# A change to a kernel

A Trainium2 kernel in Tile. Each change is traced through the code before it is run; then its result is given, and at the end why.

## The inputs

From the reference program:

~~~python
D_MODEL = 2048
BATCH = 1
SEQ = 256
DEPTH = 2
N_META = 16
N_MIXERS = 2
N_RWKV = (DEPTH + 1) // 2
N_GLA = DEPTH // 2
D_FF = 4 * D_MODEL
NORM_EPS = 1e-6
RW_HEAD = 64
RW_HEADS = D_MODEL // RW_HEAD
RW_DECAY_LORA = 96
RW_AAA_LORA = 96
RW_MV_LORA = 64
RW_GATE_LORA = 256
RW_GN_EPS = 64e-5
GLA_HEADS = 4
GLA_DK = D_MODEL // 2
GLA_DV = D_MODEL
GLA_HK = GLA_DK // GLA_HEADS
GLA_HV = GLA_DV // GLA_HEADS
GLA_GATE_LORA = 16
GLA_TAU = 16.0
GLA_CHUNK = 64
GLA_HEAD_EPS = 1e-5
GLA_IN = 2 * GLA_DK + 2 * GLA_DV + GLA_GATE_LORA
kernel_name = 'meta_rwkv7_gla_sqrelu_hybrid'
_drawn_inputs = setup_inputs
def setup_inputs(seed: int = 0) -> dict:
    key = jax.random.key(seed)
    ks = iter(jax.random.split(key, 48))
    f32 = jnp.float32
    D = D_MODEL
    def nrm(shape, scale):
        return jax.random.normal(next(ks), shape, f32) * scale
    def unif(shape, lo, hi):
        return jax.random.uniform(next(ks), shape, f32, lo, hi)
    return {
        'x': nrm((BATCH, SEQ, D), 1.0),
        'meta': nrm((N_META, D), 1.0),
        'norm_mix': 1.0 + nrm((DEPTH, D), 0.05),
        'norm_mlp': 1.0 + nrm((DEPTH, D), 0.05),
        'norm_f': 1.0 + nrm((D,), 0.05),
        'mlp_w1': nrm((DEPTH, D, D_FF), D ** -0.5),
        'mlp_w2': nrm((DEPTH, D_FF, D), D_FF ** -0.5),
        'rw_mix': unif((N_RWKV, 6, D), 0.0, 1.0),
        'rw_w_rkv': nrm((N_RWKV, 3, D, D), D ** -0.5),
        'rw_w0': unif((N_RWKV, D), -6.0, -0.5),
        'rw_w1': nrm((N_RWKV, D, RW_DECAY_LORA), D ** -0.5),
        'rw_w2': nrm((N_RWKV, RW_DECAY_LORA, D), 0.5 * RW_DECAY_LORA ** -0.5),
        'rw_a0': nrm((N_RWKV, D), 0.1),
        'rw_a1': nrm((N_RWKV, D, RW_AAA_LORA), D ** -0.5),
        'rw_a2': nrm((N_RWKV, RW_AAA_LORA, D), RW_AAA_LORA ** -0.5),
        'rw_v0': nrm((N_RWKV - 1, D), 0.1),
        'rw_v1': nrm((N_RWKV - 1, D, RW_MV_LORA), D ** -0.5),
        'rw_v2': nrm((N_RWKV - 1, RW_MV_LORA, D), RW_MV_LORA ** -0.5),
        'rw_g1': nrm((N_RWKV, D, RW_GATE_LORA), D ** -0.5),
        'rw_g2': nrm((N_RWKV, RW_GATE_LORA, D), RW_GATE_LORA ** -0.5),
        'rw_k_k': 0.85 + nrm((N_RWKV, D), 0.05),
        'rw_k_a': 1.0 + nrm((N_RWKV, D), 0.05),
        'rw_r_k': nrm((N_RWKV, RW_HEADS, RW_HEAD), 0.1),
        'rw_ln_w': 1.0 + nrm((N_RWKV, D), 0.05),
        'rw_ln_b': nrm((N_RWKV, D), 0.01),
        'rw_w_o': nrm((N_RWKV, D, D), D ** -0.5),
        'gla_w_in': nrm((N_GLA, D, GLA_IN), D ** -0.5),
        'gla_w_a2': nrm((N_GLA, GLA_GATE_LORA, GLA_DK), GLA_GATE_LORA ** -0.5),
        'gla_b_a': nrm((N_GLA, GLA_DK), 0.1),
        'gla_gn_w': 1.0 + nrm((N_GLA, GLA_DV), 0.05),
        'gla_w_o': nrm((N_GLA, GLA_DV, D), GLA_DV ** -0.5),
    }
def setup_inputs(seed=0):
    import zlib
    import numpy as np
    out = dict(_drawn_inputs(seed))
    spreads = {}
    factors = {'rw_w1': 3.741, 'rw_w2': 3.787, 'rw_ln_b': 8.0, 'gla_b_a': 3.003, 'gla_gn_w': 3.212}
    for name, (base, spread) in spreads.items():
        noise = np.random.default_rng([zlib.crc32(name.encode()), seed]).standard_normal(out[name].shape)
        drawn = base * np.exp(spread * noise) if base else spread * noise
        out[name] = __import__('jax').numpy.asarray(drawn.astype(out[name].dtype))
    for name, factor in factors.items():
        out[name] = (out[name] * factor).astype(out[name].dtype)
    return out
~~~

## The kernel

This version passes the check below. Parts that the changes do not touch are left out, as marked.

~~~python
from contextlib import ExitStack
import numpy as np
import concourse.bass as bass
import concourse.tile as tile
from concourse import mybir
from concourse._compat import with_exitstack
F32 = mybir.dt.float32
F32R = mybir.dt.float32r
AF = mybir.ActivationFunctionType
ALU = mybir.AluOpType
AX = mybir.AxisListType
PSUM = bass.MemoryType.PSUM
DRAM = bass.MemoryType.DRAM
P = 128
D = 2048
KT = D // P
NMETA = 16
SEQ = 256
T = NMETA + SEQ
TQ = 320
FF = 4 * D
NHB = FF // D
HEAD = 64
NG = 4
C = 64
NC4 = 4
DECAY = float(np.exp(-0.5))
NORM_EPS = 1e-6
GN_EPS = 64e-5
HK = 256
HV = 512
GH = 4
TAU = 16.0
HEAD_EPS = 1e-5
VEC = ["norm_mix0", "norm_mix1", "norm_mlp0", "norm_mlp1", "norm_f", "mix0", "mix1", "mix2", "mix3",
       "mix4", "mix5", "w0", "a0", "k_k", "k_a", "r_k", "ln_w", "ln_b", "gn_w"]
VI = {n: i for i, n in enumerate(VEC)}
class Kern:
    def __init__(self, ctx, tc, ap):
        self.ctx, self.tc, self.nc, self.ap = ctx, tc, tc.nc, ap
        self.cp = ctx.enter_context(tc.tile_pool(name="cp", bufs=1))
        self.wp = ctx.enter_context(tc.tile_pool(name="wp", bufs=1))
        self.ps = ctx.enter_context(tc.tile_pool(name="ps", bufs=1, space=PSUM))
        self.dp = ctx.enter_context(tc.tile_pool(name="dp", bufs=1, space=DRAM))
        self.uid = 0
        self.hp = ctx.enter_context(tc.tile_pool(name="hp", bufs=1))
        self.xp = ctx.enter_context(tc.tile_pool(name="xp", bufs=1))
        self.raw_bufs, self.hi_bufs = 3, 2
        self.split_parts = 1
    def nm(self, s):
        self.uid += 1
        return f"{s}_{self.uid}"
    def t(self, pool, shape, tag, bufs=1, dt=F32):
        return pool.tile(shape, dt, tag=tag, bufs=bufs, name=self.nm(tag))
    def xs(self, pool):
        if pool is not self.xp:
            return [self.t(pool, [P, 2, T], "x", KT, F32R) for _ in range(KT)]
        pairs = [self.t(pool, [P, 4, T], "x", KT // 2, F32R) for _ in range(KT // 2)]
        return [p[:, 2 * i : 2 * i + 2] for p in pairs for i in range(2)]
    def pt(self, tag, bufs):
        return self.ps.tile([P, 512], F32, tag=tag, bufs=bufs, name=self.nm(tag))
    def pj(self):
        return self.pt("pj", 2)
    def pm(self):
        return self.pt("pm", 1)
    def ptr(self):
        return self.pt("pt", 2)
    def pry(self):
        return self.pt("pry", 1)
    def pu(self):
        return self.pt("pu", 2)
    def vec(self, name, j):
        c = VI[name] * KT + j
        return self.vecs[:, c : c + 1]
    def consts(self):
# ... lines 76 to 87 left out
        self.b_a = self.vecs[:, len(VEC) * KT :]
        self.omka = self.t(self.cp, [P, KT], "omka")
        c = VI["k_a"] * KT
        nc.vector.tensor_scalar(out=self.omka, in0=self.vecs[:, c : c + KT], scalar1=-1.0, scalar2=1.0,
                                op0=ALU.mult, op1=ALU.add)
        self.tiny = self.t(self.cp, [P, 1], "tiny")
# ... lines 94 to 99 left out
    def wload(self, src, prio=2000):
        nc = self.nc
        with self.tc.high_priority(offset=prio) if prio else ExitStack():
            raw = self.t(self.wp, [P, 1024], "raw", self.raw_bufs)
            w = src.shape[-1]
            nc.sync.dma_start(raw[:, :w], src)
            hi = self.t(self.wp, [P, 1024], "hi", self.hi_bufs, F32R)
            lo = self.t(self.wp, [P, 1024], "lo", self.hi_bufs, F32R)
            n = w // self.split_parts
            for i in range(self.split_parts):
                h = slice(i * n, i * n + n)
                nc.scalar.copy(hi[:, h], raw[:, h])
                nc.vector.tensor_tensor(out=lo[:, h], in0=raw[:, h], in1=hi[:, h].bitcast(F32), op=ALU.subtract)
        return hi, lo
    def mm3(self, out, hi, lo, ws, xh, xl, first, last):
        nc = self.nc
        nc.tensor.matmul(out, hi[:, ws], xh, start=first, stop=False)
        nc.tensor.matmul(out, hi[:, ws], xl, start=False, stop=False)
        nc.tensor.matmul(out, lo[:, ws], xh, start=False, stop=last)
    def mms(self, hi, lo, ops, first, last):
        nc = self.nc
        for i, p in [(i, p) for i in range(len(ops)) for p in (0, 1)] + [(i, 2) for i in range(len(ops))]:
            out, ws, x = ops[i]
            nc.tensor.matmul(out, (hi, hi, lo)[p][:, ws], x[:, p % 2], start=first(i) and p == 0, stop=last(i) and p == 2)
            yield
    def proj(self, srcs, x, n, off=0, bank=None):
        ps = bank() if bank else self.pj()
        nk = 8 * len(srcs)
        for i, s in enumerate(srcs):
            hi, lo = self.wload(s)
            ops = [(ps[:, :n], slice(j * P, (j + 1) * P), x[8 * i + j][:, :, off : off + n]) for j in range(8)]
            for _ in self.mms(hi, lo, ops, lambda j: i + j == 0, lambda j: 8 * i + j == nk - 1):
                pass
        return ps[:, :n]
    def projw(self, srcs, x, off=0):
        nc = self.nc
        ps = self.pj()
        wide = ps.rearrange("p (a t) -> p a t", a=2)
        nk = 8 * len(srcs)
        for i, s in enumerate(srcs):
            hi, lo = self.wload(s)
            for j in range(8):
                kt = 8 * i + j
                ws = slice(j * P, (j + 1) * P)
                nc.tensor.matmul(wide, hi[:, ws], x[kt][:, :, off : off + SEQ], start=kt == 0, stop=False)
                nc.tensor.matmul(ps[:, :SEQ], lo[:, ws], x[kt][:, 0, off : off + SEQ], start=False, stop=kt == nk - 1)
        return ps[:, :SEQ], ps[:, SEQ:]
    def joined(self, pool, halves):
        nc = self.nc
        a, b = halves
        c = self.t(pool, [P, SEQ], "cj", 2)
        nc.scalar.copy(c, b)
        nc.vector.tensor_tensor(out=c, in0=a, in1=c, op=ALU.add)
        return c
    def addto(self, h, halves):
        for a in halves:
            self.nc.vector.tensor_tensor(out=h, in0=a, in1=h, op=ALU.add)
    def proj32(self, srcs, x, n):
        nc = self.nc
        ps = self.pj()
        for i, s in enumerate(srcs):
            with self.tc.high_priority(offset=2000):
                raw = self.t(self.wp, [P, 1024], "raw", self.raw_bufs)
                nc.sync.dma_start(raw, s)
            for j in range(8):
                kt = 8 * i + j
                nc.tensor.matmul(ps[:, :n], raw[:, j * P : (j + 1) * P], x(kt), start=kt == 0, stop=kt == 8 * len(srcs) - 1)
        return ps[:, :n]
    def rstd_from(self, pool, ss, n, scale, eps, tag, bufs=1):
        nc = self.nc
        r = self.t(pool, [P, n], tag, bufs)
        nc.scalar.activation(r, ss, AF.Ln, scale=scale, bias=self.eps[eps])
        nc.scalar.activation(r, r, AF.Exp, scale=-0.5)
        return r
    def prep(self, tmp, kt, h, gname, xt, acc, n):
        nc = self.nc
        g = self.vec(gname, kt)
        nc.scalar.mul(xt[:, 0, :n], h, g)
        nc.vector.scalar_tensor_tensor(out=xt[:, 1, :n], in0=h, scalar=g, in1=xt[:, 0, :n].bitcast(F32),
                                       op0=ALU.mult, op1=ALU.subtract)
        self.sqacc(tmp, kt, h, acc, n)
    def sqacc(self, tmp, kt, h, acc, n, bufs=1):
        nc = self.nc
        if kt == 0:
            nc.scalar.activation(acc[:, :n], h, AF.Square)
        else:
            sq = self.t(tmp, [P, T], "sq", bufs)
            nc.scalar.activation(sq[:, :n], h, AF.Square)
            nc.vector.tensor_tensor(out=acc[:, :n], in0=acc[:, :n], in1=sq[:, :n], op=ALU.add)
    def accstd(self, pool, acc, n, tag="acc", bufs=1):
        ss = self.pm()
        self.nc.tensor.matmul(ss[:, :n], self.ones, acc[:, :n], start=True, stop=True)
        return self.rstd_from(pool, ss[:, :n], n, 1.0 / D, NORM_EPS, tag, bufs)
    def mlp(self, layer, x, rstd, hres, off, done):
        nc, tc, ap = self.nc, self.tc, self.ap
        n = T - off
        w1, w2 = ap[f"mlp_w1_{layer}"], ap[f"mlp_w2_{layer}"]
        with ExitStack() as es:
            hp = es.enter_context(tc.tile_pool(name=f"hid{layer}", bufs=1, side="right", reuse_waits="tile"))
            def up(b):
                hid = []
                for f in range(KT):
                    src = [w1[b * KT + f, i] for i in range(2)]
                    ps = self.joined(hp, self.projw(src, x)) if n == SEQ else self.proj(src, x, n)
                    z = self.t(hp, [P, T], "z", 2)[:, :n]
                    nc.vector.scalar_tensor_tensor(out=z, in0=ps, scalar=0.0, in1=rstd, op0=ALU.max, op1=ALU.mult)
# ... lines 206 to 212 left out
            def down(b, hid):
                for f in range(KT):
                    src = [w2[f, 2 * b + i] for i in range(2)]
                    self.addto(hres[:, f, off:], self.projw(src, hid) if n == SEQ else [self.proj(src, hid, n)])
                    if b == NHB - 1:
                        done(f)
# ... lines 219 to 224 left out
    def rwkv(self, done):
        nc, tc, ap = self.nc, self.tc, self.ap
        tt = lambda o, a, b, op=ALU.mult: nc.vector.tensor_tensor(out=o, in0=a, in1=b, op=op)
        outer = ExitStack()
        rp = outer.enter_context(tc.tile_pool(name="rw", bufs=1, reuse_waits="tile"))
# ... lines 230 to 232 left out
        rr = [self.t(rp, [P, T], f"r{i}") for i in range(KT)]
        WC = self.t(rp, [P, KT, NC4], "WC")
        early = ExitStack()
        ep = early.enter_context(tc.tile_pool(name="early", bufs=1, side="right", reuse_waits="tile"))
        early2 = ExitStack()
        e2 = early2.enter_context(tc.tile_pool(name="early2", bufs=1, side="right", reuse_waits="tile"))
# ... lines 239 to 249 left out
        for kt in range(0, KT, 2):
# ... lines 251 to 254 left out
        ss = self.pm()[:, :T]
# ... lines 256 to 258 left out
        def mixed(o, kt, i):
            nc.vector.scalar_tensor_tensor(out=o, in0=d[:, kt], scalar=self.vec(f"mix{i}", kt), in1=hnp[:, kt, 1:],
                                           op0=ALU.mult, op1=ALU.add)
        def hl(mt, xm):
            nc.scalar.copy(mt[:, 0], xm)
            tt(mt[:, 1], xm, mt[:, 0].bitcast(F32), ALU.subtract)
        def mix1(i, mt, kt):
            xm = self.t(e2, [P, T], "xm", 2)
            mixed(xm, kt, i)
            hl(mt, xm)
        def mix(i, pool):
            out = [self.t(pool, [P, 2, T], "x", KT, F32R) for _ in range(KT)]
            for kt in range(KT):
                mix1(i, out[kt], kt)
            return out
        def mix32(i, pool):
            x = [self.t(pool, [P, 2, T], "x", KT) for _ in range(KT // 2)]
            for kt in range(KT):
                mixed(x[kt // 2][:, kt % 2], kt, i)
            return lambda kt: x[kt // 2][:, kt % 2]
        wr, wk, wv = (ap[f"w_rkv{i}"] for i in range(3))
        lw = ap["lora1"]
        pair = lambda w, f: [w[f, 0], w[f, 1]]
        NR = KT // 2
# ... lines 283 to 288 left out
        for kt in range(KT):
# ... lines 290 to 295 left out
            hl(xr[kt], xm)
            hi, lo = self.wload(ap["w_r0"][kt], 0)
            for _ in self.mms(hi, lo, [(pss[f], slice(f * P, f * P + P), xr[kt]) for f in range(NR)],
                              lambda f: kt == 0, lambda f: kt == KT - 1):
                pass
        for kt in range(KT):
            tt(d[:, kt], hnp[:, kt, :T], hnp[:, kt, 1:], ALU.subtract)
        for f in range(NR):
            nc.scalar.copy(rr[f], pss[f])
        xw = mix32(1, ep)
        xa = mix32(4, ep)
        tc.keep_in_program_order(nc.scalar.preload_act_table_set("sigmoid_and_others"))
        for f in (NR, NR + 1):
            nc.scalar.copy(rr[f], self.proj(pair(wr, f), xr, T))
        low = self.t(self.hp, [P, KT * T], "hres", 1, F32R)
        tw, ta = (low[:, i * 2 * T : (i + 1) * 2 * T].rearrange("p (h t) -> p h t", h=2) for i in range(2))
        for x, i, fn in ((tw, 0, AF.Tanh), (ta, 1, AF.Copy)):
            v = self.t(ep, [P, T], "kk", 2)
            nc.scalar.activation(v, self.proj32(pair(lw, i), (xw, xa)[i], T), fn)
            hl(x, v)
        l2 = {}
        def low_rank(f):
            raw = self.t(e2, [P, 2 * P], "l2", 3)
            nc.sync.dma_start(raw, ap["lora2"][f])
            o = 4 * T + f % 6 * 4 * P
            hi, lo = (low[:, o + 2 * P * i : o + 2 * P * i + 2 * P] for i in range(2))
            nc.scalar.copy(hi, raw)
            tt(lo, raw, hi.bitcast(F32), ALU.subtract)
            l2[f] = hi, lo
        def lora(f):
            hi, lo = l2[f]
            st = self.t(ep, [P, 2, T], ("ca", "bk")[f % 2], 2)
            zw, za = self.pm(), self.pry()
            for z, x, i in ((zw, tw, 0), (za, ta, 1)):
                self.mm3(z[:, :T], hi, lo, slice(i * P, i * P + P), x[:, 0], x[:, 1], True, True)
            sg = self.t(ep, [P, T], "iW", 2)
            nc.scalar.activation(sg, zw[:, :T], AF.Sigmoid, bias=self.vec("w0", f))
            nc.scalar.activation(st[:, 1], za[:, :T], AF.Sigmoid, bias=self.vec("a0", f))
            nc.vector.tensor_tensor_scan(out=st[:, 0], data0=m64, data1=sg, initial=0.0, op0=ALU.mult, op1=ALU.add)
            nc.sync.dma_start(cad[f], st.rearrange("p a t -> p (a t)"))
            if f + 4 < KT:
                low_rank(f + 4)
        for f in range(4):
            low_rank(f)
        xg = mix32(5, ep)
        for f in range(NR + 2, KT):
            nc.scalar.copy(rr[f], self.proj(pair(wr, f), xr, T))
            if f == NR + 2:
                for i in range(2):
                    nc.scalar.activation(gs[i], self.proj32(pair(lw, 2 + i), xg, T), AF.Sigmoid)
                xk = mix(2, ep)
            for i in range(3 if f < 14 else 2):
                lora(3 * (f - 10) + i if f < 14 else 12 + 2 * (f - 14) + i)
        hres = self.hres = self.t(self.hp, [P, KT, T], "hres")
        tc.keep_in_program_order(nc.scalar.preload_act_table_set("natural_log_exp_and_others"))
        five = lambda x: x[:, :TQ].rearrange("p (c t) -> p c t", c=5)
        bks, ars = ([self.t(ep, [P, 5, 2, C], n, 2) for _ in range(2)] for n in ("bk", "ar"))
        kks, iWs = ([self.t(ep, [P, TQ], n, 2) for _ in range(2)] for n in ("kk", "iW"))
        kxs = [self.t(ep, [P, 2, TQ], "kx", 2) for _ in range(2)]
        Wfs = [self.t(ep, [P, TQ + 1], "W", 2) for _ in range(2)]
        for i in range(2):
            nc.gpsimd.memset(ars[i][:, 4], 0.0)
            for x in (kks[i], iWs[i]):
                nc.gpsimd.memset(x[:, T:], 0.0)
            nc.gpsimd.memset(kxs[i][:, :, T:], 0.0)
            nc.gpsimd.memset(Wfs[i][:, T + 1 :], 0.0)
            nc.gpsimd.memset(Wfs[i][:, 0:1], 1.0)
        left = ExitStack()
        slot = lambda tag, n: self.t(self.wp if tag in ("hi", "lo", "raw") else self.xp if tag == "x" else lp, [P, n], tag,
                                     dict(ring=3, hi=2, lo=2, raw=self.raw_bufs, x=KT // 2)[tag])
        order = [(c, g) for g in range(4) for c in range(2)] + [(c, g) for c in (2, 3) for g in range(4)]
        order += [(4, g) for g in range(4)]
        loaded = []
        def uload(c, g):
            t = slot("ring", 1024).rearrange("p (a f n) -> p a f n", a=2, f=4)
            for i, d in enumerate((bkd, ard)):
                nc.sync.dma_start(t[:, i], d[c][:, 4 * g : 4 * g + 4])
            return t
        def more():
            if order:
                loaded.append((uload(*order[0]), *order.pop(0)))
        def bsum(f):
            rk = self.pu()[:, :T]
            nc.tensor.matmul(rk, self.bones, rr[f], start=True, stop=True)
            nc.scalar.copy(rr[f], rk)
        cas = {}
        def caload(f):
            cas[f] = self.t(ep, [P, 2, T], "ca", 2)
            nc.sync.dma_start(cas[f].rearrange("p a t -> p (a t)"), cad[f])
        caload(0)
        for f in range(KT):
            if f + 1 < KT:
                caload(f + 1)
            r = rr[f]
            bk, ar, kk, iW, kx, Wf = (b[f % 2] for b in (bks, ars, kks, iWs, kxs, Wfs))
            W = Wf[:, 1:]
            ps = self.proj(pair(wk, f), xk, T, bank=self.ptr if f % 2 else None)
            ca = cas.pop(f)
            sq = self.t(ep, [P, T], "sq", 2)
            nc.scalar.activation(W[:, :T], ca[:, 0], AF.Exp, scale=-DECAY)
            nc.scalar.activation(iW[:, :T], ca[:, 0], AF.Exp, scale=DECAY)
            nc.scalar.mul(kk[:, :T], ps, self.vec("k_k", f))
            nc.scalar.activation(sq, kk[:, :T], AF.Square)
            kn = kx[:, 0, :T]
            nc.scalar.activation(kn, ca[:, 1], AF.Identity, scale=self.vec("k_a", f), bias=self.omka[:, f : f + 1])
            if f:
                bsum(f - 1)
            ss = self.pm()[:, :T]
            nc.tensor.matmul(ss, self.bones, sq, start=True, stop=True)
            nc.scalar.activation(sq, ss, AF.Ln, bias=self.tiny)
            nc.scalar.activation(sq, sq, AF.Exp, scale=-0.5)
            tt(kn, ps, kn)
            nc.vector.scalar_tensor_tensor(out=kk[:, :T], in0=sq, scalar=1e12, in1=kk[:, :T], op0=ALU.min, op1=ALU.mult)
            tt(ar[:, :, 0], five(kk), five(Wf))
            nc.scalar.copy(ar[:, :, 0, 0], kk[:, ::C])
            tt(kx[:, 1, :T], kk[:, :T], ca[:, 1])
            tt(bk.rearrange("p c s t -> p s c t"), kx.rearrange("p s (c t) -> p s c t", c=5),
               five(iW).unsqueeze(1).to_broadcast([P, 2, 5, C]))
            nc.sync.dma_start(bkd[:, :, f].rearrange("c p n -> p c n"), bk.rearrange("p c s t -> p c (s t)"))
            tt(ar[:, :4, 1], r[:, : 4 * C].rearrange("p (c t) -> p c t", c=4), W[:, : 4 * C].rearrange("p (c t) -> p c t", c=4))
            tt(ar[:, 4, 1, : T - 4 * C], r[:, 4 * C :], W[:, 4 * C : T])
            nc.sync.dma_start(ard[:, :, f].rearrange("c p n -> p c n"), ar.rearrange("p c s t -> p c (s t)"))
            nc.vector.scalar_tensor_tensor(out=r, in0=r, scalar=self.vec("r_k", f), in1=kn, op0=ALU.mult, op1=ALU.mult)
            nc.scalar.copy(WC[:, f], W[:, C - 1 : 4 * C : C])
            if f == 3:
                xv = self.xs(self.xp)
                for kt in range(KT):
                    mix1(3, xv[kt], kt)
                early2.close()
                lp = left.enter_context(tc.tile_pool(name="rec0", bufs=1, reuse_waits="tile"))
                AMs = [self.t(lp, [P, 32, P], "AM0")]
                more()
                more()
            if f == 8:
                more()
        bsum(KT - 1)
        early.close()
        rec = ExitStack()
        kp = rec.enter_context(tc.tile_pool(name="rec", bufs=1, side="right", reuse_waits="tile"))
        AM2, AM1, AM3 = (self.t(kp, [P, 32, P], f"AM{c}") for c in (2, 1, 3))
        AMs += [AM1, AM2, AM3]
        AMr = self.t(kp, [64, 32, 64], "AMr")
        TA, X, T2 = (self.t(kp, [P, 32, 32], n) for n in ("TA", "X", "T2"))
        X4 = T2.rearrange("p a b -> p (a b)")[0:64, :512].rearrange("p (a b) -> p a b", a=16)
        sb = self.t(kp, [P, KT, HEAD], "S")
        amof = lambda c: AMs[c] if c < NC4 else AMr
        def scores(t, c, g, bank):
            n = C if c < NC4 else 32
            pv = [bank().rearrange("p (h m) -> p h m", h=4)[: 2 * n, :, : 2 * n] for _ in range(2)]
            for p in range(4):
                for q in range(2):
                    rows = slice(64 * q, 64 * q + 64)
                    ar = t[rows, 1, p].rearrange("p (s t) -> p s t", s=2)[:, :, :n]
                    for u in range(2):
                        nc.tensor.matmul(pv[q][n * u : n * u + n, p], t[rows, 0, p, C * u : C * u + n], ar,
                                         start=True, stop=True)
            pe(0.95)
            return lambda: mask(c, g, pv, n)
        def mask(c, g, pv, n):
            mk = self.maskA if c < NC4 else self.maskR
            for q in range(2):
                dve(0.73 if c < NC4 else 0.44)
                tt(amof(c)[:, 8 * g + q : 8 * g + 8 : 2], pv[q], mk.unsqueeze(1).to_broadcast([2 * n, 4, 2 * n]))
        upd = lambda n: self.t(kp, [P, 256], "upd", 1)[:, :n]
        cost = lambda n: 0.19 + 0.00103 * n
        clock = [0.0, 0.0]
        todo, slack = [], [1.0]
        def pe(us):
            clock[0] += us
            fill()
        def dve(us):
            clock[1] = max(clock) + us
        def fill(all=False):
            while todo:
                if todo[0][1] is None:
                    todo[0][1] = next(todo[0][0], "end")
                c = todo[0][1]
                if c == "end":
                    todo.pop(0)
                    continue
                if not all and clock[1] + c > clock[0] + slack[0]:
                    return
                clock[1] = max(clock[1], clock[0] - 2.0) + c
                todo[0][1] = None
        def eliminate(X, n, rows):
            k = rows.stop - rows.start
            x = X[rows]
            for s in range(1, n - 1):
                a, m = n - 1 - s, s
                yield cost(a * m)
                w = upd(a * m)[rows].rearrange("p (a b) -> p a b", a=a)
                tt(w, x[:, s + 1 : n, s : s + 1].to_broadcast([k, a, m]), x[:, s : s + 1, :m].to_broadcast([k, a, m]))
                yield cost(a * m)
                tt(x[:, s + 1 : n, :m], x[:, s + 1 : n, :m], w, ALU.add)
        def invert(i):
            bands = [(2 * i + a, b) for a in range(2) for b in range(2)]
            diag = lambda c, u: AMs[c][64 + 32 * u : 96 + 32 * u, :, 32 * u : 32 * u + 32]
            halves = (slice(0, 16), slice(16, 32))
            for b, (c, u) in enumerate(bands):
                nc.scalar.copy(TA[32 * b : 32 * b + 32], diag(c, u))
            for k in halves:
                yield 1.15
                nc.vector.transpose(X[:, k], TA.rearrange("p h t -> p t h")[:, k])
            nc.gpsimd.memset(X.rearrange("p a b -> p (a b)")[:, ::33], 1.0)
            yield from eliminate(X, 32, slice(0, P))
            for k in halves:
                yield 1.15
                nc.vector.transpose(T2.rearrange("p h s -> p s h")[:, k], X.rearrange("p t s -> p s t")[:, k])
            for k in halves:
                yield 1.15
                nc.vector.transpose(TA.rearrange("p h t -> p t h")[:, k], X[:, k])
            yield 1.3
            for b, (c, u) in enumerate(bands):
                (nc.scalar.copy if b < 2 else nc.vector.tensor_copy)(diag(c, u), TA[32 * b : 32 * b + 32])
            yield 0.65
            nc.vector.tensor_copy(X[64:96], T2[0:32])
        def invert_short():
            a = AMr[32:64, :, 0:16].rearrange("p h t -> p t h")
            yield 1.15
            nc.vector.transpose(X4[32:64], a)
            nc.gpsimd.memset(X4[32:64].rearrange("p a b -> p (a b)")[:, ::33], 1.0)
            yield from eliminate(X4, 16, slice(32, 64))
            yield 1.15
            nc.vector.transpose(a, X4[32:64])
        def merge(c, bank, second, ve=False):
            am, t11, qs, pq = AMs[c], (X, T2)[c % 2], (TA, X)[c % 2], bank()
            for h in range(32):
# ... lines 523 to 536 left out
        def geom(c):
            full = c < NC4
            n = C if full else 32
            lo, up = slice(0, n), slice(n, 2 * n)
            return full, n, C if full else T - NC4 * C, amof(c), lo, up, (up, lo)
        def bload(z, c):
            BKz[z] = slot("ring", 1024).rearrange("p (f n) -> p f n", f=8)
            nc.sync.dma_start(BKz[z], bkd[c][:, 8 * z : 8 * z + 8])
        def aload(z, c):
            ARz[z, c] = slot("x", 1024).rearrange("p (f n) -> p f n", f=8)
            nc.sync.dma_start(ARz[z, c], ard[c][:, 8 * z : 8 * z + 8])
# ... lines 548 to 564 left out
        def keys(z, c):
            bkts[z] = slot("lo", 1024).rearrange("p (f n) -> p f n", f=8)
            for j in range(2):
                pb = self.ptr()
                for p in range(4):
                    nc.tensor.transpose(pb[:, p * P : p * P + P], BKz[z][:, 4 * j + p], self.ident)
                nc.scalar.copy(bkts[z][:, 4 * j : 4 * j + 4], pb.rearrange("p (f n) -> p f n", f=4))
            pe(1.05)
        def sides(z, c):
            full, n, nr, am, lo, up, at = geom(c)
            ra, uv = ras[z, c], uvs[z, c]
            nc.scalar.mul(uv[up, 0::2], ra[at[0]], -1.0)
            dve(0.65)
            nc.vector.tensor_scalar(out=uv[up, 1::2], in0=ra[at[1]], scalar1=-1.0, scalar2=None, op0=ALU.mult)
        def inner1(z, c, i):
            full, n, nr, am, lo, up, at = geom(c)
            nc.tensor.matmul(ras[z, c][at[i % 2], i // 2], am[:n, 16 * z + i, :n], uvs[z, c][:n, i], start=i < 2,
                             stop=c == 0 and i > 13)
        def inner(z, c):
            ras[z, c] = half(self.pj())
            for i in range(16):
                inner1(z, c, i)
            pe(1.0)
# ... lines 588 to 591 left out
            def a_part(p, q):
                rows = slice(64 * q, 64 * q + 64)
                nc.tensor.matmul(ra[at[q], p], AR[rows, p, :n], sb[rows, 8 * z + p], start=False, stop=p == 7)
            def r_part(p, q):
                rows = slice(64 * q, 64 * q + 64)
                nc.tensor.matmul(ry[rows, p, :nr], sb[rows, 8 * z + p], AR[rows, p, C : C + nr], start=p == 0, stop=False)
# ... lines 598 to 629 left out
        def learn(z, c):
            uv, pS = uvs[z, c], half(self.pu())
            for i in range(16):
                k = slice(64 * (i % 2), 64 * (i % 2) + 64)
                nc.tensor.matmul(pS[k, i // 2], bkts[z][:, i // 2, k], uv[:, i], start=i < 2, stop=i > 13)
            s, w = sb[:, 8 * z : 8 * z + 8], WC[:, 8 * z : 8 * z + 8, c].unsqueeze(2).to_broadcast([P, 8, HEAD])
            pe(1.05)
            if c:
                dve(0.69)
                tt(s, pS, s, ALU.add)
            dve(0.69)
            tt(s, s if c else pS, w)
        def emit(z, c):
            full, n, nr, am, lo, up, at = geom(c)
            uv, ry = uvs[z, c], rys[z, c] if c else half((self.pry if z else self.pm)())
            for i in range(16):
                k = slice(64 * (i % 2), 64 * (i % 2) + 64)
                nc.tensor.matmul(ry[k, i // 2, :nr], uv[: 2 * n, i], am[: 2 * n, 16 * z + i, n : n + nr],
                                 start=c == 0 and i < 2, stop=i > 13)
            pe(1.05)
            nc.scalar.copy(hres[:, 8 * z : 8 * z + 8, c * C : c * C + nr], ry[:, :, :nr])
        gw = lambda f: AMs[0 if f < 15 else 1].rearrange("p a b -> p (a b)")[:, f % 15 * T : f % 15 * T + T]
        g2s = {}
        def gate(f, ve=False):
            if f % 4 == 0:
                g2s[f // 4] = slot("raw", 1024).rearrange("p (f i n) -> p f i n", f=4, i=2)
                nc.sync.dma_start(g2s[f // 4], ap["g2"][f : f + 4].rearrange("f p i n -> p f i n"))
            pg = self.ptr()[:, :T]
            for i in range(2):
                nc.tensor.matmul(pg, g2s[f // 4][:, f % 4, i], gs[i], start=i == 0, stop=i == 1)
            pe(1.0)
            if ve:
                dve(0.44)
                nc.vector.tensor_copy(gw(f), pg)
            else:
                nc.scalar.copy(gw(f), pg)
        def bonus(f):
            nc.vector.scalar_tensor_tensor(out=rr[f], in0=rr[f], scalar=self.vec("ln_b", f), in1=gw(f), op0=ALU.add,
                                           op1=ALU.mult)
        def bonuses():
            for f in range(10):
                yield 0.52
                bonus(f)
        yo = []
        ys = {}
        def variance(f):
            sq = ys[f] = (TA, X)[f % 6 // 3].rearrange("p a b -> p (a b)")[:, f % 3 * T : f % 3 * T + T]
            nc.scalar.activation(sq, hres[:, f], AF.Square)
            va = self.pm()[:, :T]
            nc.tensor.matmul(va, self.bones, sq, start=True, stop=True)
            nc.scalar.activation(sq, va, AF.Ln, scale=1.0 / HEAD, bias=self.eps[GN_EPS])
            nc.scalar.activation(sq, sq, AF.Exp, scale=-0.5)
        def scaled(f):
            sq = ys[f]
            nc.vector.scalar_tensor_tensor(out=sq, in0=hres[:, f], scalar=self.vec("ln_w", f), in1=sq, op0=ALU.mult,
                                           op1=ALU.mult)
            nc.sync.dma_start(hres[:, f], ap["hT"][:, f])
            tt(sq, sq, gw(f))
            tt(sq, sq, rr[f], ALU.add)
            nc.scalar.copy(yo[f][:, 0], sq)
        def low(f):
            tt(yo[f][:, 1], ys[f], yo[f][:, 0].bitcast(F32), ALU.subtract)
        srcs = [s for f in range(KT) for s in pair(wv, f)] + [ap["rw_oK"][k] for k in range(KT)]
        weights = []
        def ahead():
            if srcs:
                weights.append(self.wload(srcs.pop(0)))
        def v_proj(f):
            ps = self.pj()[:, :T]
            for i in range(2):
                hi, lo = weights.pop(0)
                ops = [(ps, slice(j * P, j * P + P), xv[8 * i + j]) for j in range(8)]
                for n, _ in enumerate(self.mms(hi, lo, ops, lambda j: i + j == 0, lambda j: 8 * i + j == KT - 1)):
                    if n == 2 and (f, i) != (KT - 1, 1):
                        ahead()
                    if n % 3 == 2:
                        yield
            nc.scalar.copy(hres[:, f], ps)
        def unit():
            m = scores(*loaded.pop(0), self.pu if len(order) % 2 else self.ptr)
            more()
            return m
        self.split_parts = 2
        ahead()
        with tc.manual_schedule(engines={mybir.EngineType.PE, mybir.EngineType.DVE}):
            later, step, mstep = [], 0, None
            at = [16 * f + s for f in range(KT) for s in ((4, 9, 14) if f < 2 else (4, 12) if f == 2 or 8 < f < 15 else ())]
            for f in range(KT):
                for _ in v_proj(f):
                    step += 1
                    pe(0.376)
                    if step % 8 == 2 and step < 16 * KT - 4:
                        dve(1.34)
                    for x in [x for x in later if x[0] <= step]:
                        later.remove(x)
                        x[1]()
                    if step in at:
                        later.append((step + 4, unit()))
                        if step == 44:
                            later.append((49, lambda: todo.append([invert(0), None])))
                    if step % 16 == 12:
                        later.append((16 * f + 21, lambda f=f: (dve(0.44), tt(rr[f], rr[f], hres[:, f]))))
                    if step > 50 and not todo and mstep is None:
                        mstep = step + 8
                    if mstep and step - mstep in (0, 1, 5, 6):
                        k = step - mstep
                        merge(k % 5, self.pry if k % 5 else self.pm, k > 4)
                    if mstep and step == max(mstep + 8, 245):
                        todo.append([invert(1), None])
                    if step == 249:
                        bload(0, 0)
                        centre(0, 0, ("x", "x"))
                    if step == 252:
                        keys(0, 0)
            for x in later:
                x[1]()
            if mstep is None or mstep + 6 >= 16 * KT:
                raise RuntimeError(f"{mstep}")
            slack[0] = 0.25
# ... lines 749 to 754 left out
            for c in range(5):
                if c:
# ... lines 757 to 759 left out
                    if c == 1:
                        centre(1, 2, ("x", "hi"))
                    if c == 2:
                        merge(3, self.ptr, False)
                    if c == 3:
                        centre(1, 4, ("x",))
# ... lines 766 to 785 left out
                if c == 0:
                    centre(0, 2, ("x", "hi"))
                if c == 1:
                    for f in range(5):
# ... lines 790 to 792 left out
                    fill(True)
                    merge(2, self.ptr, False, True)
                    gate(8, True)
                    gate(9)
                    merge(2, self.ptr, True, True)
                    todo.append([invert_short(), None])
                    todo.append([bonuses(), None])
                if c == 2:
                    merge(3, self.ptr, True)
                    centre(0, 4, ("x",))
                if c == 3:
# ... lines 804 to 817 left out
            low(0)
            gate(14)
            gate(15)
            ahead()
            scaled(1)
            NB = 7
            pss = [b()[:, :T] for b in (self.pj, self.pj, self.ptr, self.ptr, self.pu, self.pu, self.pry)]
            for kt in range(KT):
                if kt + 2 < KT:
                    if kt + 2 > 9:
                        bonus(kt + 2)
                    scaled(kt + 2)
                if kt + 1 < KT:
                    low(kt + 1)
                hi, lo = weights.pop(0)
                ops = [(pss[f], slice(f * P, f * P + P), yo[kt]) for f in range(NB)]
                for i, _ in enumerate(self.mms(hi, lo, ops, lambda f: kt == 0, lambda f: kt == KT - 1)):
                    if i == 8 and kt + 3 < KT:
                        variance(kt + 3)
                if kt < KT - 2:
                    ahead()
        rec.close()
        left.close()
        self.split_parts = 1
        for f in range(KT):
            ps = pss[f] if f < NB else self.proj(pair(ap["rw_o"], f), yo, T)
            tt(hres[:, f], ps, hres[:, f], ALU.add)
            done(f)
        outer.close()
    def gla(self, x, rstd, hres, done):
        nc, tc, ap = self.nc, self.tc, self.ap
        tt = lambda o, a, b, op=ALU.mult: nc.vector.tensor_tensor(out=o, in0=a, in1=b, op=op)
        es = ExitStack()
        gp = es.enter_context(tc.tile_pool(name="gla", bufs=1, side="right", reuse_waits="tile"))
        win = ap["gla_in"]
        pair = lambda f: [win[f, 0], win[f, 1]]
        gc = self.t(gp, [P, 832], "gc")
        nc.sync.dma_start(gc, ap["gcst"])
        mG = gc[:, 0:T]
        mk = [gc[:, 272:528], gc[:, 528:784], gc[:16, 784 : 784 + 48]]
        mk2 = self.t(gp, [16, 64], "mk2")
        nc.sync.dma_start(mk2, ap["gmask2"])
        wa2 = self.t(gp, [P, 1024], "wa2")
# ... lines 861 to 863 left out
        za = self.t(gp, [P, T], "za")
        tt(za, self.proj(pair(48), x, T), rstd)
        rs = rstd[:, NMETA:]
        oT = [self.t(self.x2p, [P, 2, T], "x", KT, F32R) for _ in range(KT)]
        ext = [128, 256, 256, 320]
        KX = [self.t(gp, [P, 2, ext[i]], f"KX{i}") for i in range(4)]
        for i in range(4):
            nc.gpsimd.memset(KX[i][:, :, NMETA + C * (i + 1) :], 0.0)
        VV = [[self.t(gp, [P, 3, HV], f"V{n}{i}", 1, F32R) for n in "hl"] for i in range(2)]
# ... lines 873 to 875 left out
        A = self.t(gp, [P, 3, 2, SEQ], "A", 1, F32R)
        nc.gpsimd.memset(A[:, 2].bitcast(F32), 0.0)
        def hl(h, l, src):
            nc.scalar.copy(h, src)
            tt(l, src, h.bitcast(F32), ALU.subtract)
        for hd in range(GH):
            Q = self.t(gp, [P, 2, SEQ], "Q", 2)
            pzs = []
            for dt in range(2):
                j = 2 * hd + dt
                pzs.append((self.pry if dt else self.pm)()[:, :T])
                nc.tensor.matmul(pzs[dt], wa2[:, j * P : (j + 1) * P], za, start=True, stop=True)
            for dt in range(2):
                j, pz = 2 * hd + dt, pzs[dt]
                bj = self.b_a[:, j : j + 1]
                ab = self.t(gp, [P, T], "ab", 2)
                nc.scalar.activation(ab, pz, AF.Abs, bias=bj)
                nc.scalar.activation(ab, ab, AF.Exp, scale=-1.0)
                nc.scalar.activation(ab, ab, AF.Ln, bias=1.0)
                mn = self.t(gp, [P, T], "mn", 2)
                nc.vector.tensor_scalar(out=mn, in0=pz, scalar1=bj, scalar2=0.0, op0=ALU.add, op1=ALU.min)
# ... lines 897 to 899 left out
                eb, enb = self.t(gp, [P, T], "eb", 2), self.t(gp, [P, T], "enb", 2)
                nc.scalar.activation(eb, cum, AF.Exp, scale=1.0 / TAU)
                nc.scalar.activation(enb, cum, AF.Exp, scale=-1.0 / TAU)
                dec = self.t(gp, [P, T], "dec", 2)
                tt(dec[:, :NMETA], cum[:, NMETA - 1 : NMETA].to_broadcast([P, NMETA]), cum[:, :NMETA], ALU.subtract)
                c4 = cum[:, NMETA:].rearrange("p (c t) -> p c t", c=4)
                tt(dec[:, NMETA:].rearrange("p (c t) -> p c t", c=4), c4[:, :, C - 1 : C].to_broadcast([P, 4, C]), c4,
                   ALU.subtract)
                nc.scalar.activation(dec, dec, AF.Exp, scale=1.0 / TAU)
                pq = self.joined(gp, self.projw(pair(j), x, NMETA))
                nc.vector.scalar_tensor_tensor(out=Q[:, dt], in0=pq, scalar=HK ** -0.5, in1=rs, op0=ALU.mult, op1=ALU.mult)
# ... lines 911 to 923 left out
            VH, VL = VV[hd % 2]
# ... lines 925 to 993 left out
def trunk(ctx, tc, ap):
    K = Kern(ctx, tc, ap)
    nc = tc.nc
    out = ap["out"]
    st = {}
    def operand(gname, off, pool):
        def f(kt):
            if kt == 0:
                p = pool()
                st["x"] = K.xs(p)
                st["acc"] = K.t(K.sp, [P, T], "acc")
            K.prep(K.sp, kt, K.hres[:, kt, off:], gname, st["x"][kt], st["acc"], T - off)
        return f
    def x2():
        K.x2p = K.sp = ctx.enter_context(tc.tile_pool(name="x2", bufs=1, side="right", reuse_waits="tile"))
        return K.x2p
# ... lines 1010 to 1015 left out
    def last(kt):
        if kt == 0:
            st["acc"] = K.t(K.sp, [P, T], "acc")
        h = K.hres[:, kt, NMETA:]
        K.sqacc(K.sp, kt, h, st["acc"], SEQ)
        nc.scalar.mul(h, h, K.vec("norm_f", kt))
# ... lines 1022 to 1027 left out
def _tiles(w):
    k, f = w.shape
    return np.ascontiguousarray(w.reshape(k // 1024, 8, P, f // P, P).transpose(3, 0, 2, 1, 4)).reshape(
        f // P, k // 1024, P, 1024)
def _pad(w, cols):
    out = np.zeros((w.shape[0], cols), w.dtype)
    out[:, : w.shape[1]] = w
    return out
def _cols(v):
    return v.reshape(-1, P).T
# ... lines 1038 to 1056 left out
def kernel(**inputs):
# ... lines 1058 to 1093 left out
    ap = {k: nc.dram_tensor(k + "_d", v.shape, _mybir.dt.from_np(v.dtype), kind="ExternalInput").ap()
          for k, v in arr.items()}
    ap["out"] = nc.dram_tensor("out_d", (P, KT, n), F32, kind="ExternalOutput").ap()
# ... lines 1097 to 1102 left out
~~~

## The check

Each version is built for the chip and then run in the instruction-level simulator with its race detector on. The run must end, and the outputs must be finite and agree with the reference within bounds. A version can fail by a data race, a semaphore race, a deadlock, NaN or inf, wrong values, a read of memory that it has not written, or a refusal by the build. The simulator fills memory that was never written with NaN and refuses most reads of bytes that still belong to an earlier tile. Tile gives a tile its slot at its first write; tiles of one tag take their slots in the order in which the code first writes them, while other ready work may be reordered; a deadlock over slots is found when the kernel is built.

## Change 1, to the kernel above

~~~diff
--- before.py
+++ after.py
@@ -123,14 +123,18 @@
             nc.tensor.matmul(out, (hi, hi, lo)[p][:, ws], x[:, p % 2], start=first(i) and p == 0, stop=last(i) and p == 2)
             yield
     def proj(self, srcs, x, n, off=0, bank=None):
+        out = {}
+        for _ in self.proj_steps(srcs, x, n, out, off, bank):
+            pass
+        return out["ps"]
+    def proj_steps(self, srcs, x, n, out, off=0, bank=None):
         ps = bank() if bank else self.pj()
+        out["ps"] = ps[:, :n]
         nk = 8 * len(srcs)
         for i, s in enumerate(srcs):
             hi, lo = self.wload(s)
             ops = [(ps[:, :n], slice(j * P, (j + 1) * P), x[8 * i + j][:, :, off : off + n]) for j in range(8)]
-            for _ in self.mms(hi, lo, ops, lambda j: i + j == 0, lambda j: 8 * i + j == nk - 1):
-                pass
-        return ps[:, :n]
+            yield from self.mms(hi, lo, ops, lambda j: i + j == 0, lambda j: 8 * i + j == nk - 1)
     def projw(self, srcs, x, off=0):
         nc = self.nc
         ps = self.pj()
@@ -363,7 +367,7 @@
         left = ExitStack()
         slot = lambda tag, n: self.t(self.wp if tag in ("hi", "lo", "raw") else self.xp if tag == "x" else lp, [P, n], tag,
                                      dict(ring=3, hi=2, lo=2, raw=self.raw_bufs, x=KT // 2)[tag])
-        order = [(c, g) for g in range(4) for c in range(2)] + [(c, g) for c in (2, 3) for g in range(4)]
+        order = [(0, g) for g in range(4)] + [(1, g) for g in range(4)] + [(c, g) for c in (2, 3) for g in range(4)]
         order += [(4, g) for g in range(4)]
         loaded = []
         def uload(c, g):
@@ -382,29 +386,27 @@
         def caload(f):
             cas[f] = self.t(ep, [P, 2, T], "ca", 2)
             nc.sync.dma_start(cas[f].rearrange("p a t -> p (a t)"), cad[f])
-        caload(0)
-        for f in range(KT):
-            if f + 1 < KT:
-                caload(f + 1)
-            r = rr[f]
-            bk, ar, kk, iW, kx, Wf = (b[f % 2] for b in (bks, ars, kks, iWs, kxs, Wfs))
-            W = Wf[:, 1:]
-            ps = self.proj(pair(wk, f), xk, T, bank=self.ptr if f % 2 else None)
-            ca = cas.pop(f)
-            sq = self.t(ep, [P, T], "sq", 2)
-            nc.scalar.activation(W[:, :T], ca[:, 0], AF.Exp, scale=-DECAY)
+        part = {}
+        def ahead_of(f):
+            kx, Wf, iW, ca = kxs[f % 2], Wfs[f % 2], iWs[f % 2], cas[f]
+            nc.scalar.activation(Wf[:, 1 : T + 1], ca[:, 0], AF.Exp, scale=-DECAY)
             nc.scalar.activation(iW[:, :T], ca[:, 0], AF.Exp, scale=DECAY)
+            nc.scalar.activation(kx[:, 0, :T], ca[:, 1], AF.Identity, scale=self.vec("k_a", f), bias=self.omka[:, f : f + 1])
+        def front(f, ps):
+            kk, kn = kks[f % 2], kxs[f % 2][:, 0, :T]
+            sq = part[f] = self.t(ep, [P, T], "sq", 2)
+            nc.scalar.activation(sq, ps, AF.Square, scale=self.vec("k_k", f))
             nc.scalar.mul(kk[:, :T], ps, self.vec("k_k", f))
-            nc.scalar.activation(sq, kk[:, :T], AF.Square)
-            kn = kx[:, 0, :T]
-            nc.scalar.activation(kn, ca[:, 1], AF.Identity, scale=self.vec("k_a", f), bias=self.omka[:, f : f + 1])
-            if f:
-                bsum(f - 1)
-            ss = self.pm()[:, :T]
+            tt(kn, ps, kn)
+        def back_sum(f):
+            sq, ss = part[f], self.pm()[:, :T]
             nc.tensor.matmul(ss, self.bones, sq, start=True, stop=True)
             nc.scalar.activation(sq, ss, AF.Ln, bias=self.tiny)
             nc.scalar.activation(sq, sq, AF.Exp, scale=-0.5)
-            tt(kn, ps, kn)
+        def back(f):
+            r, sq, ca = rr[f], part.pop(f), cas.pop(f)
+            bk, ar, kk, iW, kx, Wf = (b[f % 2] for b in (bks, ars, kks, iWs, kxs, Wfs))
+            W, kn = Wf[:, 1:], kx[:, 0, :T]
             nc.vector.scalar_tensor_tensor(out=kk[:, :T], in0=sq, scalar=1e12, in1=kk[:, :T], op0=ALU.min, op1=ALU.mult)
             tt(ar[:, :, 0], five(kk), five(Wf))
             nc.scalar.copy(ar[:, :, 0, 0], kk[:, ::C])
@@ -417,27 +419,37 @@
             nc.sync.dma_start(ard[:, :, f].rearrange("c p n -> p c n"), ar.rearrange("p c s t -> p c (s t)"))
             nc.vector.scalar_tensor_tensor(out=r, in0=r, scalar=self.vec("r_k", f), in1=kn, op0=ALU.mult, op1=ALU.mult)
             nc.scalar.copy(WC[:, f], W[:, C - 1 : 4 * C : C])
-            if f == 3:
+        rest = ExitStack()
+        rest.enter_context(tc.manual_schedule(engines={mybir.EngineType.PE}))
+        caload(0)
+        ahead_of(0)
+        for f in range(KT):
+            if f + 1 < KT:
+                caload(f + 1)
+            for n, _ in enumerate(self.proj_steps(pair(wk, f), xk, T, part, bank=self.ptr if f % 2 else None)):
+                if n == 23 and f:
+                    back_sum(f - 1)
+                    back(f - 1)
+                    if f + 1 < KT:
+                        ahead_of(f + 1)
+            if f == 0:
+                ahead_of(1)
+            front(f, part["ps"])
+            if f > 1:
+                bsum(f - 2)
+            if f == 2:
                 xv = self.xs(self.xp)
-                for kt in range(KT):
+            if 1 < f < 13:
+                for kt in range(KT * (f - 2) // 11, KT * (f - 1) // 11):
                     mix1(3, xv[kt], kt)
+            if f == 12:
                 early2.close()
                 lp = left.enter_context(tc.tile_pool(name="rec0", bufs=1, reuse_waits="tile"))
                 AMs = [self.t(lp, [P, 32, P], "AM0")]
                 more()
                 more()
-            if f == 8:
                 more()
-        bsum(KT - 1)
-        early.close()
         rec = ExitStack()
-        kp = rec.enter_context(tc.tile_pool(name="rec", bufs=1, side="right", reuse_waits="tile"))
-        AM2, AM1, AM3 = (self.t(kp, [P, 32, P], f"AM{c}") for c in (2, 1, 3))
-        AMs += [AM1, AM2, AM3]
-        AMr = self.t(kp, [64, 32, 64], "AMr")
-        TA, X, T2 = (self.t(kp, [P, 32, 32], n) for n in ("TA", "X", "T2"))
-        X4 = T2.rearrange("p a b -> p (a b)")[0:64, :512].rearrange("p (a b) -> p a b", a=16)
-        sb = self.t(kp, [P, KT, HEAD], "S")
         amof = lambda c: AMs[c] if c < NC4 else AMr
         def scores(t, c, g, bank):
             n = C if c < NC4 else 32
@@ -711,7 +723,7 @@
             return m
         self.split_parts = 2
         ahead()
-        with tc.manual_schedule(engines={mybir.EngineType.PE, mybir.EngineType.DVE}):
+        with tc.manual_schedule(engines={mybir.EngineType.DVE}):
             later, step, mstep = [], 0, None
             at = [16 * f + s for f in range(KT) for s in ((4, 9, 14) if f < 2 else (4, 12) if f == 2 or 8 < f < 15 else ())]
             for f in range(KT):
@@ -723,6 +735,22 @@
                     for x in [x for x in later if x[0] <= step]:
                         later.remove(x)
                         x[1]()
+                    if step == 4:
+                        back_sum(KT - 1)
+                    if step == 8:
+                        bsum(KT - 2)
+                        dve(3.3)
+                        back(KT - 1)
+                    if step == 18:
+                        bsum(KT - 1)
+                        early.close()
+                        kp = rec.enter_context(tc.tile_pool(name="rec", bufs=1, side="right", reuse_waits="tile"))
+                        AM2, AM1, AM3 = (self.t(kp, [P, 32, P], f"AM{c}") for c in (2, 1, 3))
+                        AMs += [AM1, AM2, AM3]
+                        AMr = self.t(kp, [64, 32, 64], "AMr")
+                        TA, X, T2 = (self.t(kp, [P, 32, 32], n) for n in ("TA", "X", "T2"))
+                        X4 = T2.rearrange("p a b -> p (a b)")[0:64, :512].rearrange("p (a b) -> p a b", a=16)
+                        sb = self.t(kp, [P, KT, HEAD], "S")
                     if step in at:
                         later.append((step + 4, unit()))
                         if step == 44:
@@ -836,6 +864,7 @@
                         variance(kt + 3)
                 if kt < KT - 2:
                     ahead()
+        rest.close()
         rec.close()
         left.close()
         self.split_parts = 1
~~~

### Trace

1. Hunks in diff order.
 - `proj` becomes a wrapper over the generator `proj_steps`; the bank is stored in `out["ps"]`.
 - `order` now lists chunk 0 for g=0..3, then chunk 1. It drives tag `ring` (3 slots) and the reads of `bkd`/`ard`.
 - The key loop splits into `ahead_of`, `front`, `back_sum`, `back`, over tags `ca`, `sq`, the paired buffers and bank `pm`.
 - A PE manual schedule `rest` opens before the loop. `mix1(3, ...)` is spread over f=2..12. `early2.close()`, `rec0`, AM0 and three `more()` move to f=12. The `kp` allocations leave this place.
 - The v_proj block schedules DVE only, inside `rest`. `back_sum(15)` lands at step 4, `back(15)` at step 8, and `bsum(15)` plus the `kp` tiles at step 18.
 - `rest.close()` is added after the loop that forms the first `NB` = 7 output products.

2. `proj_steps`. The lambdas capture `i`, and `mms` evaluates them while `i` has its current value, because `yield from` finishes one source before the next. Each source gives 8×2+8 = 24 yields, so 48 per f, numbered 0..47. `n == 23` is the last matmul of source 0. For i=1, `i + j == 0` is never true, so start is set only on the first matmul. `part` holds the key "ps" beside integer keys, which do not collide. The accumulation is unchanged.

3. `back_sum(f-1)` between matmuls of an open group: does its start flag clear the open group's bits? The Trainium skill's PSUM page gives `first_mm` the whole 2 KiB bank of its own output as zero region. The ones-sum writes `self.pm()`, while the open group sits in `pj` or `pt`. Different tags hold different banks, so the partial sums survive.

4. The double buffers. Trip f=0: `ahead_of(0)` ran before; `front(0)` writes `kks[0]` and `kxs[0]`; `ahead_of(1)` fills index 1. Trip f=1 at n=23: `back_sum(0)`, `back(0)`, then `ahead_of(2)` refills index 0, after `back(0)` has read `kx`, `iW`, `Wf`. Then `front(1)` uses index 1. Trip 15: `back(14)` at n=23, no `ahead_of(16)`, `front(15)` on index 1, leaving `back(15)` pending. `ahead_of` writes kn with the k_a affine and `front` multiplies it by `ps`, as before. Squaring with `scale=k_k` gives the same function as squaring the product.

5. Tag `ca` with 2 slots. At the head of trip f, `caload(f + 1)` wants the slot of `cas[f-1]`, whose last reader is `back(f-1)` at n=23 of the same trip. Could that lock? The pending write is a DMA on the sync engine, which is not in the manual set, so wloads and the `bkd` stores can go ahead of it. The first consumer of the new tile is `ahead_of(f+1)`, which follows `back(f-1)`. PE at n=23 needs only `sq` from `front(f-1)`. There is no cycle. `cas.pop` also happens after `ahead_of` has used the tile.

6. `rr` and `bsum`. `back(f)` scales `rr[f]` in trip f+1, and `bsum(f)` runs at the end of trip f+2. `bsum(14)` comes at step 8, after `back(14)` in trip 15; `bsum(15)` comes at step 18, after `back(15)` at step 8. The first addition into `rr[0]` is at step 21. These orders hold.

7. `mix1(3)`: the ranges `KT*(f-2)//11` to `KT*(f-1)//11` run from 0 (f=2) to 16 (f=12) and are contiguous, so all 16 `xv` tiles are written, the last before `early2.close()`.

8. Loads made at f=12. `order` begins (0,0), (0,1), (0,2). `uload` reads `d[c][:, 4 * g : 4 * g + 4]`: f=0..3, 4..7 and 8..11. `back(11)` ran at n=23 of trip 12, so its stores to `bkd[:, :, 11]` and `ard[:, :, 11]` are traced before those loads. All three are sound and fill the three ring slots.

9. The fourth load. v_proj yields at `n % 3 == 2`: 8 per source, 16 per f, so step 4 falls inside f=0. `at` starts with 4, 9, 14, 20, 25, 30, 36, 44. At step 4, after `back_sum(KT - 1)`, the code evaluates `later.append((step + 4, unit()))`. `unit()` runs at once: only its returned mask is delayed. It does `scores(*loaded.pop(0), ...)` for (0,0), then `more()`, which issues `uload(0, 3)`.
 That reads `bkd[0][:, 12:16]` and `ard[0][:, 12:16]`.

10. Who has written f=12..15 by then? `back(12)`, `back(13)` and `back(14)` ran in trips 13, 14 and 15. `back(15)` is called only under `if step == 8:`, four steps later in the trace. Its two lines, `nc.sync.dma_start(bkd[:, :, f]...` and `nc.sync.dma_start(ard[:, :, f]...`, are the only printed stores to column 15.

11. Could scheduling rescue the load? Dependencies follow traced accesses: the load comes first and the store second, so the overlap is a write-after-read and the store is held behind the load. Waiting for a ring slot delays the load but drags the store with it. No schedule makes the store precede the read. The old order did not meet this: its `back` work for f=15 was traced whole before the first `unit()`.

12. Is column 15 filled otherwise? The declaration of `bkd`/`ard` is in left-out lines 230-232. The printed code memsets only SBUF buffers, and `dp` is a DRAM pool with one buffer. Nothing printed fills it, so those bytes are unwritten and hold the NaN fill.

13. Where the data goes. The ring tile reaches `scores` at step 20, the fourth unit, with p=3 carrying f=15 into both operands: heads 30 and 31 of AM0. `mask` multiplies by `mk`, and NaN times 0 stays NaN, so `invert(0)` and the outputs would be spoiled as well. The bad read itself comes first, in the DMA of step 4.

14. Remaining places. (0,3) is the only early load of group 3: step 9 loads (1,0), step 14 (1,1), step 20 (1,2), step 25 (1,3), the last after step 8. AM1 is first written by the mask of (1,0), whose unit is at step 25; `kp` opens at step 18. The masks at steps 8, 13 and 18 touch AM0 only. `invert(0)` is queued at step 49, after the eighth unit's mask at 48. `early.close()` at step 18 follows the last `ep` reader, `back(15)`. Whether nested `manual_schedule` contexts combine as the edit assumes is builder behaviour not shown; nothing printed refuses them.

15. Weighing. The certain fault on every schedule is `uload(0, 3)` at step 4 reading column 15 of `bkd` and `ard` before `back(15)` stores it. The order is enforced by the write-after-read edge, so a race is not the expected report. The forecast is a read of never-written memory; a NaN report from the fill is the nearest alternative.

Verdict before the run: it reads memory that it has not written, or goes out of bounds (chance of passing: 4 in 100).

### Result

The version produced NaN or inf.

~~~text
NonfiniteError: bkd_4_78 has 16384 nan elements, 25%
~~~

## Trying a fix

Step 9 found this fault, with steps 10 to 12: `bkd_4_78` is read by `uload(0, 3)`. Four columns of 128 by 128 elements make 65536, and 16384, or 25%, is column 15. `back(KT - 1)` must be traced before that first `unit()`, so it moves to step 4.

~~~diff
--- before.py
+++ after.py
@@ -738,8 +738,8 @@
                     if step == 4:
                         back_sum(KT - 1)
+                        dve(3.3)
+                        back(KT - 1)
                     if step == 8:
                         bsum(KT - 2)
-                        dve(3.3)
-                        back(KT - 1)
                     if step == 18:
                         bsum(KT - 1)
~~~

The step 4 block stands above `if step in at`, so both stores of column 15 now precede `uload(0, 3)` and the load waits for them. `back(15)` needs from PE only `back_sum(15)`, traced just before it, so the fixed DVE order closes no cycle. `bsum(14)` takes its `pu` bank after the mask at step 8. No tile is added. The main risk is a race or wrong values of the split loop that the NaN hid. Chance of passing: 77 in 100.

The patched version passed the check.

The pass confirms that column 15 was read before its store. The patch cures that, though it was not run on a chip. "must be traced before that first `unit()`" is too strong: listing (0,3) later in `order` would also serve. "needs from PE only `back_sum(15)`" omits the f=15 projection, which `front` consumed earlier. Given up are the four steps between `back_sum(15)` and `back(15)`; `bsum(KT - 2)` stays at step 8, now traced after `back(15)`.

## Why change 1 failed

The rule is Tile's: its edges follow the order in which accesses are traced, so a store traced after an overlapping load is held behind it. The NaN fill comes from the check. Before the change, the key loop traced all of f=15 before any `unit()`, so no load of group 3 could precede it. A chip would be harmed too, by the same order: the load would bring whatever DRAM held into the scores of heads 30 and 31 (not run).

The trace in hindsight. The cause was right, and steps 9 to 12 decided it. The result was reported as NaN, which step 15 put only second, as "the nearest alternative"; its first choice, "a read of never-written memory", named the same bad access by another report. Step 6 is wrong in one word: it calls the write to `rr[0]` at step 21 an addition, but `tt(rr[f], rr[f], hres[:, f])` takes the default `op=ALU.mult`; the order that the step checks still holds. Step 4 lists `front(0)` before `ahead_of(1)`, while the code calls `ahead_of(1)` first; they use different buffers, so nothing follows from it. Step 12 rested on left-out lines, the declaration of `bkd`; the message settles that one column's worth of the loaded block held NaN. Step 14's doubt about nested schedules is settled by the patched version, which keeps them and passes.

To carry over. When a loop's last stage is postponed past its end, list each later load of the buffer that stage stores to, with the step at which it is issued, and check that every column it reads is stored before it in the trace; a load that does not touch the postponed column may come earlier. Re-deriving the order of a prefetch list matters as much as the stage's own reads.
